# Prefetching expert 1's first two down-projection chunks during the mixer, with the weight ring, SBUF layout and DMA scratch adjusted to make room

A Trainium2 kernel in raw Bass, reviewed for correctness before it was run.

## The reference

~~~python
import math
import jax, jax.numpy as jnp
from jax import lax
import numpy as np
D_MODEL = 1024
BATCH = 1
SEQ = 512
DEPTH = 1
HEAD_DIM = 64
HEADS_PER_GROUP = 4
DILATION_GROUPS = ((128, 1), (512, 4), (2048, 16))
N_GROUPS = len(DILATION_GROUPS)
N_ATTN_HEADS = N_GROUPS * HEADS_PER_GROUP
ATTN_WIDTH = N_ATTN_HEADS * HEAD_DIM
ATTN_OUT_WIDTH = HEADS_PER_GROUP * HEAD_DIM
QUERY_BLOCK = 128
CONV_WIDTH = D_MODEL // 2
CONV_KERNEL = 31
N_BRANCHES = 2
SPLIT_POINTS = (ATTN_WIDTH, 2 * ATTN_WIDTH, 3 * ATTN_WIDTH, 3 * ATTN_WIDTH + 2 * CONV_WIDTH)
IN_COLS = 3 * ATTN_WIDTH + 2 * CONV_WIDTH + N_BRANCHES * D_MODEL
N_BUCKETS = 32
MAX_DISTANCE = 2048
N_EXPERTS = 16
N_EXPERT_GROUPS = 4
EXPERTS_PER_GROUP = N_EXPERTS // N_EXPERT_GROUPS
TOP_K = 2
D_FF_EXPERT = D_MODEL
MOE_BLOCK = 128
ALPHA = (2 * DEPTH) ** 0.25
BETA = (8 * DEPTH) ** -0.25
LN_EPS = 1e-5
kernel_name = "hybrid_dilated_attn_conformer_grouped_moe_deepnorm"
def layer_norm(x, g, b):
    xf = x.astype(jnp.float32)
    mu = xf.mean(-1, keepdims=True)
    var = jnp.square(xf - mu).mean(-1, keepdims=True)
    y = (xf - mu) * lax.rsqrt(var + LN_EPS) * g.astype(jnp.float32) + b.astype(jnp.float32)
    return y.astype(x.dtype)
def t5_bucket(dist):
    max_exact = N_BUCKETS // 2
    n = jnp.maximum(dist, 0)
    nf = jnp.maximum(n, 1).astype(jnp.float32)
    large = max_exact + (jnp.log(nf / max_exact) / math.log(MAX_DISTANCE / max_exact)
                         * (N_BUCKETS - max_exact)).astype(jnp.int32)
    large = jnp.minimum(large, N_BUCKETS - 1)
    return jnp.where(n < max_exact, n, large)
def dilated_group_attention(q, k, v, rel_bias, window, dilation):
    B, S, H, dh = q.shape
    r = dilation
    L = S // r
    W = window // r
    bq = math.gcd(L, QUERY_BLOCK)
    nb = L // bq
    bk = bq + W
    qb = q.reshape(B, nb, bq, r, H, dh)
    pad = ((0, 0), (W, 0), (0, 0), (0, 0), (0, 0))
    kp = jnp.pad(k.reshape(B, L, r, H, dh), pad)
    vp = jnp.pad(v.reshape(B, L, r, H, dh), pad)
    kidx = jnp.arange(nb)[:, None] * bq + jnp.arange(bk)[None, :]
    kb = kp[:, kidx]
    vb = vp[:, kidx]
    qi = jnp.arange(bq)[:, None]
    kj = jnp.arange(bk)[None, :]
    dist = qi + W - kj
    key_pos = (jnp.arange(nb) * bq)[:, None, None] + kj[None] - W
    valid = (dist >= 0) & (dist <= W) & (key_pos >= 0)
    bias = jnp.moveaxis(rel_bias[t5_bucket(dist * r)], -1, 0)
    s = jnp.einsum('bnqchd,bnkchd->bnchqk', qb, kb).astype(jnp.float32) * (dh ** -0.5)
    s = s + bias.astype(jnp.float32)
    s = jnp.where(valid[None, :, None, None], s, -jnp.inf)
    m = s.max(-1, keepdims=True)
    p = jnp.exp(s - m)
    den = p.sum(-1)
    o = jnp.einsum('bnchqk,bnkchd->bnqchd', p / den[..., None], vb.astype(jnp.float32))
    o = o.reshape(B, S, H, dh)
    lse = m[..., 0] + jnp.log(den)
    lse = jnp.transpose(lse, (0, 1, 4, 2, 3)).reshape(B, S, H)
    return o, lse
def conformer_conv(u, conv_w, conv_b, ln_g, ln_b, w_out):
    a, gate = jnp.split(u, 2, axis=-1)
    h = a * jax.nn.sigmoid(gate)
    h = lax.conv_general_dilated(h, conv_w[:, None, :], window_strides=(1,),
                                 padding=[(CONV_KERNEL - 1, 0)],
                                 dimension_numbers=('NWC', 'WIO', 'NWC'),
                                 feature_group_count=CONV_WIDTH) + conv_b
    h = jax.nn.silu(layer_norm(h, ln_g, ln_b))
    return h @ w_out
def gated_mixer(x, w_in, rel_bias, conv_w, conv_b, conv_ln_g, conv_ln_b, w_attn_out, w_conv_out, w_o):
    B, S, _ = x.shape
    proj = x @ w_in
    q, k, v, u, g = jnp.split(proj, list(SPLIT_POINTS), axis=-1)
    q = q.reshape(B, S, N_ATTN_HEADS, HEAD_DIM)
    k = k.reshape(B, S, N_ATTN_HEADS, HEAD_DIM)
    v = v.reshape(B, S, N_ATTN_HEADS, HEAD_DIM)
    outs, lses = [], []
    for gi, (window, dilation) in enumerate(DILATION_GROUPS):
        hs = slice(gi * HEADS_PER_GROUP, (gi + 1) * HEADS_PER_GROUP)
        o, lse = dilated_group_attention(q[:, :, hs], k[:, :, hs], v[:, :, hs],
                                         rel_bias[:, hs], window, dilation)
        outs.append(o)
        lses.append(lse)
    mix_w = jax.nn.softmax(jnp.stack(lses), axis=0)
    attn = jnp.einsum('gbsh,gbshd->bshd', mix_w, jnp.stack(outs))
    attn = attn.reshape(B, S, ATTN_OUT_WIDTH).astype(x.dtype)
    attn_branch = attn @ w_attn_out
    conv_branch = conformer_conv(u, conv_w, conv_b, conv_ln_g, conv_ln_b, w_conv_out)
    gates = jax.nn.sigmoid(g.astype(jnp.float32)).astype(x.dtype).reshape(B, S, N_BRANCHES, D_MODEL)
    merged = gates[:, :, 0] * attn_branch + gates[:, :, 1] * conv_branch
    return merged @ w_o
def grouped_moe(x2d, router_w, w_gu, w_dn):
    N, D = x2d.shape
    probs = jax.nn.softmax((x2d @ router_w).astype(jnp.float32), axis=-1)
    grp = probs.reshape(N, N_EXPERT_GROUPS, EXPERTS_PER_GROUP)
    group_score = lax.top_k(grp, TOP_K)[0].sum(-1)
    g_sel = jnp.argmax(group_score, axis=-1)
    in_group = jnp.take_along_axis(grp, g_sel[:, None, None], axis=1)[:, 0]
    top_vals, top_local = lax.top_k(in_group, TOP_K)
    expert_idx = g_sel[:, None] * EXPERTS_PER_GROUP + top_local
    gate_w = top_vals / top_vals.sum(-1, keepdims=True)
    n_slots = N * TOP_K
    e_flat = expert_idx.reshape(-1).astype(jnp.int32)
    tok = jnp.arange(n_slots) // TOP_K
    counts = jnp.zeros((N_EXPERTS,), jnp.int32).at[e_flat].add(1)
    padded = (counts + MOE_BLOCK - 1) // MOE_BLOCK * MOE_BLOCK
    pad_end = jnp.cumsum(padded)
    pad_start = pad_end - padded
    cnt_start = jnp.cumsum(counts) - counts
    order = jnp.argsort(e_flat, stable=True)
    sorted_e = e_flat[order]
    rank = jnp.arange(n_slots) - cnt_start[sorted_e]
    dest = jnp.zeros((n_slots,), jnp.int32).at[order].set((pad_start[sorted_e] + rank).astype(jnp.int32))
    n_blocks = -(-(n_slots + N_EXPERTS * (MOE_BLOCK - 1)) // MOE_BLOCK)
    buf = jnp.zeros((n_blocks * MOE_BLOCK, D), x2d.dtype).at[dest].set(x2d[tok])
    block_e = jnp.minimum(jnp.searchsorted(pad_end, jnp.arange(n_blocks) * MOE_BLOCK, side='right'),
                          N_EXPERTS - 1)
    def expert_block(args):
        xb, e = args
        a, b = jnp.split(xb @ w_gu[e], 2, axis=-1)
        return (jax.nn.silu(a) * b) @ w_dn[e]
    y_buf = lax.map(expert_block, (buf.reshape(n_blocks, MOE_BLOCK, D), block_e)).reshape(-1, D)
    y_slots = y_buf[dest].reshape(N, TOP_K, D)
    return jnp.einsum('nk,nkd->nd', gate_w.astype(x2d.dtype), y_slots)
def setup_inputs(seed: int = 0) -> dict:
    key = jax.random.key(seed)
    ks = jax.random.split(key, 18)
    f32 = jnp.float32
    def nrm(k, shape, fan_in, scale=1.0):
        return jax.random.normal(k, shape, f32) * (scale * fan_in ** -0.5)
    def gain(k, shape):
        return 1.0 + 0.02 * jax.random.normal(k, shape, f32)
    def small(k, shape):
        return 0.02 * jax.random.normal(k, shape, f32)
    x = jax.random.normal(ks[0], (BATCH, SEQ, D_MODEL), f32)
    w_in = nrm(ks[1], (DEPTH, D_MODEL, IN_COLS), D_MODEL)
    w_in = w_in.at[..., 2 * ATTN_WIDTH:3 * ATTN_WIDTH].multiply(BETA)
    return {
        "x": x,
        "w_in": w_in,
        "w_attn_out": nrm(ks[2], (DEPTH, ATTN_OUT_WIDTH, D_MODEL), ATTN_OUT_WIDTH),
        "w_conv_out": nrm(ks[3], (DEPTH, CONV_WIDTH, D_MODEL), CONV_WIDTH),
        "w_o": nrm(ks[4], (DEPTH, D_MODEL, D_MODEL), D_MODEL, BETA),
        "conv_w": nrm(ks[5], (DEPTH, CONV_KERNEL, CONV_WIDTH), CONV_KERNEL),
        "conv_b": small(ks[6], (DEPTH, CONV_WIDTH)),
        "conv_ln_g": gain(ks[7], (DEPTH, CONV_WIDTH)),
        "conv_ln_b": small(ks[8], (DEPTH, CONV_WIDTH)),
        "ln_mix_g": gain(ks[9], (DEPTH, D_MODEL)),
        "ln_mix_b": small(ks[10], (DEPTH, D_MODEL)),
        "expert_w_gate_up": nrm(ks[11], (DEPTH, N_EXPERTS, D_MODEL, 2 * D_FF_EXPERT), D_MODEL, BETA),
        "expert_w_down": nrm(ks[12], (DEPTH, N_EXPERTS, D_FF_EXPERT, D_MODEL), D_FF_EXPERT, BETA),
        "ln_ffn_g": gain(ks[13], (DEPTH, D_MODEL)),
        "ln_ffn_b": small(ks[14], (DEPTH, D_MODEL)),
        "router_w": nrm(ks[15], (D_MODEL, N_EXPERTS), D_MODEL),
        "rel_bias": 0.5 * jax.random.normal(ks[16], (N_BUCKETS, N_ATTN_HEADS), f32),
    }
def reference(x, w_in, w_attn_out, w_conv_out, w_o, conv_w, conv_b, conv_ln_g, conv_ln_b,
              ln_mix_g, ln_mix_b, expert_w_gate_up, expert_w_down, ln_ffn_g, ln_ffn_b,
              router_w, rel_bias):
    B, S, D = x.shape
    for l in range(DEPTH):
        h = gated_mixer(x, w_in[l], rel_bias, conv_w[l], conv_b[l], conv_ln_g[l], conv_ln_b[l],
                        w_attn_out[l], w_conv_out[l], w_o[l])
        x = layer_norm(ALPHA * x + h, ln_mix_g[l], ln_mix_b[l])
        m = grouped_moe(x.reshape(B * S, D), router_w, expert_w_gate_up[l], expert_w_down[l])
        x = layer_norm(ALPHA * x + m.reshape(B, S, D), ln_ffn_g[l], ln_ffn_b[l])
    return x
_drawn_inputs = setup_inputs
def setup_inputs(seed=0):
    import zlib
    import numpy as np
    out = dict(_drawn_inputs(seed))
    spreads = {}
    factors = {'conv_b': 6.404,
     'conv_ln_g': 25.363,
     'conv_ln_b': 64.631,
     'ln_ffn_g': 20.876,
     'ln_ffn_b': 21.752,
     'rel_bias': 20.761,
     'ln_mix_b': 2.702,
     'w_attn_out': 3.86}
    for name, (base, spread) in spreads.items():
        noise = np.random.default_rng([zlib.crc32(name.encode()), seed]).standard_normal(out[name].shape)
        drawn = base * np.exp(spread * noise) if base else spread * noise
        out[name] = __import__('jax').numpy.asarray(drawn.astype(out[name].dtype))
    for name, factor in factors.items():
        out[name] = (out[name] * factor).astype(out[name].dtype)
    return out
~~~

## The kernel before

This version passed the check below.

Parts that the change does not touch are left out, as marked.

~~~python
from contextlib import ExitStack
import math
import numpy as np
import concourse.bass as bass
from concourse import mybir
F32 = mybir.dt.float32
F32R = mybir.dt.float32r
I32 = mybir.dt.int32
ALU = mybir.AluOpType
ACT = mybir.ActivationFunctionType
AX = mybir.AxisListType
P = 128
D = 1024
S = 512
NT = S // P
KT = D // P
HD = 64
NG = 3
DIL = (1, 4, 16)
HPG = 4
GW = HPG * HD
AW = NG * GW
CW = D // 2
CT = CW // P
TAPS = 31
NBUCKET = 32
MAXDIST = 2048
NE = 16
EG = 4
FF = D
ALPHA = 2.0 ** 0.25
EPS = 1e-5
NEG = -1.0e30
GTW = 384
CH = 2048
CC = CH // KT
RM, HM = 3, 2
RE = 16
AHEAD = 4
LATER = 2
EARLY = (5, 7, 26, 27)
GU, DN = 8, 4
TAB = 32
MAXOV = TAB - 1 - NE
HALF = P // 2
STRIP = 32
STACK = 32 + HPG
PIECES = ((0, 1), (1, 2), (2, 4), (4, 6), (6, 8))
SHARE = (2, 3, 1, 1, 1, 4, 2, 6, 1, 3, 3, 3, 3, 3, 2, 2)
WIDE = 7
ROUTER_OPS = 20
BY_PLACE = (0, 1, WIDE, 5, 9, 10, 11, 12, 13, 6, 14, 15, 2, 3, 4, 8)
FIXED = NE - 1
SECOND = TAB - 1
SKIP = 8 * S
STEPS = [(i, half) for i in range(FIXED) for half in ((None,) if SHARE[i] <= 3 else (0, 1))]
EXTRA = len(STEPS) - FIXED
def strips_of(i):
    return SHARE[i] if isinstance(i, int) else SHARE[FIXED]
def slots_of(i):
    return STRIP * strips_of(i)
def ring_slot(p):
    return None if p in EARLY else (p - sum(q < p for q in EARLY)) % RE
def freed_by(p):
    return max(q for q in range(p) if ring_slot(q) == ring_slot(p))
def banks_of(j):
# ... lines 67 to 87 left out
GATE_AT, DOWN_AT, STATIC = chunk_places()
LATER_AT = GATE_AT[2] + GU
SPLIT = {GATE_AT[j] + c for j, (_, half) in enumerate(STEPS) if half is not None for c in range(gates(half))}
LATE = STATIC - 12 * FIXED
LATE_SLOTS = [ring_slot(STATIC - RE + k) for k in range(12)]
REST_SLOTS = [ring_slot(STATIC - DN + k) for k in range(DN)]
PRESUM = 2
LATE_BANK = 5
# ... lines 96 to 108 left out
CHUNKS = mixer_chunks()
NM = len(CHUNKS)
U_STEPS = range(0, 8)
QKV_STEPS = range(8, 26)
PAIR_STEPS = range(18, 22)
PAIR = 9
G1_STEPS = range(26, 34)
G0_STEPS = range(34, 42)
CONV_STEPS = range(42, 50)
ATTN_STEPS = range(50, 58)
UNITS = NG * NT
UNIT_STEP = [14 + u if u < 4 else 20 + u - 4 if u < 8 else 26 + u - 8 for u in range(UNITS)]
STEP_UNIT = {s: u for u, s in enumerate(UNIT_STEP)}
# ... lines 122 to 144 left out
CONV_PLAN = conv_plan()
STEP_END = [s for s in range(58) if chunk_of_step(s)[2]]
def tokens(row, g, i):
    return row[..., i * P:(i + 1) * P] if g == 0 else row[..., i::4]
def build(nc, x, w_attn_out, w_conv_out, w_o, ln_mix_g, ln_mix_b, expert_w_gate_up, expert_w_down,
# ... lines 150 to 152 left out
    with ctx:
        base = (nc.sbuf_base + 63) // 64 * 64
        KB = 1024
        def at(name, shape, dt, kb):
            return nc.alloc_sbuf_tensor_at(name, shape, dt, offset=base + int(kb * KB)).ap()
        def sem(name):
            return ctx.enter_context(nc.semaphore(name))
        xh = at("xh", [P, KT, S], F32R, 0)
        xl = at("xl", [P, KT, S], F32R, 16)
        raw_m = [at(f"raw_m{s}", [P, CH], F32, 32 + 8 * s) for s in range(RM)]
        hi_m = [at(f"hi_m{s}", [P, CH], F32R, 56 + 8 * s) for s in range(HM)]
        lo_m = [at(f"lo_m{s}", [P, CH], F32R, 72 + 8 * s) for s in range(HM)]
        qk = at("qk", [P, 2, 2, 2, S], F32, 88)
        sg0 = at("sg0", [P, KT, S], F32, 88)
        x1 = at("x1", [P, NT, D], F32, 88)
        vv = [at(f"vv{g}", [P, NT, GW], F32, (104, 108, 156)[g]) for g in range(NG)]
        bm = at("bm", [P, 2, 2, 2 * P], F32, 112)
        bm12 = at("bm12", [P, 2, 2, 2, P], F32, 116)
        sc = at("sc", [P, 2, 2, 2, 2 * P], F32, 120)
        glu = at("glu", [P, 2, S], F32, 120)
        aTh = at("aTh", [P, 2, S], F32R, 120)
        aTl = at("aTl", [P, 2, S], F32R, 124)
        pT = at("pT", [P, 2 * S], F32, 128)
        oT = at("oT", [P, NG, 2, S], F32, 132)
        sg1 = at("sg1", [P, KT, S], F32, 144)
        xr = at("xr", [P, KT, S], F32, 144)
        hg = at("hg", [P, CT, S + TAPS - 1], F32, 160)
        ctm = at("ctm", [P, NT, CW], F32, 160)
        cacc = at("cacc", [P, CT, S], F32, 168.5)
        ch = at("ch", [P, CT, S], F32R, 168.5)
        cl = at("cl", [P, CT, S], F32R, 176.5)
        lnm = at("lnm", [P, D], F32, 112)
        csil = at("csil", [P, 2, S], F32, 128)
        RAW_KB = (184.5, 160, 168.5, 176.5, 152, 40, 48, 32, 0, 16, 56, 72, 64, 80, 8, 24)
        raw_e = [at(f"raw_e{s}", [P, CH], F32, RAW_KB[s]) for s in range(RE)]
        raw_0 = at("raw_0", [P, CH], F32, 112)
        raw_1 = [at(f"raw_1{k}", [P, D], F32, (120, 148)[k]) for k in range(2)]
        gate_0 = at("gate_0", [P, CH], F32, 137)
        gate_1 = [at(f"gate_1{k}", [P, D], F32, (104, 124)[k]) for k in range(2)]
        xe = [at(f"xe{s}", [P, D], F32, (104, 108)[s]) for s in range(2)]
        xe2 = at("xe2", [HALF, D], F32, 112)
        ye2 = at("ye2", [HALF, D], F32, 112)
        ye = [at(f"ye{s}", [P, D], F32, (116, 120)[s]) for s in range(2)]
        pick = at("pick", [P, 512], F32, 192.5)
        zeros = at("zeros", [P, 512], F32, 192.5)
        last_pick = at("last_pick", [P, NT, P], F32, 192.5)
        ye_last = at("ye_last", [P, 512], F32, 120)
        pe_sel = at("pe_sel", [P, 2, NT, P], F32, 128)
        slot_sel = at("slot_sel", [P, NT, 2, P], F32, 128)
        entries = at("entries", [P, NT, 2, TAB, 3], F32, 132)
        table = at("table", [P, TAB, 3], F32, 132)
        holes = at("holes", [P, TAB, 2], F32, 132.5)
        wide = at("wide", [P, TAB, NE], F32, 132)
        wide2 = at("wide2", [P, TAB, NE], F32, 134)
        x1T = [at("x1T0", [P, D], F32, 128), at("x1T1", [P, D], F32, 132)]
        lgT = [at(f"lgT{s}", [P, P], F32, 136 + s / 2) for s in range(2)]
        strip = at("strip", [P, 3, 512], F32, 136)
        hT = [at(f"hT{s}", [P, 3, 4, 2, STRIP], F32, (142, 130)[s]) for s in range(2)]
        gate_diag = at("gate_diag", [P, 2, NT, P], F32, 112)
        xt_strip = [at(f"xt_strip{s}", [P, KT * (3, 6)[s] * STRIP], F32, (145, 124)[s]) for s in range(2)]
        yt = [at(f"yt{t}", [P, 2, D], F32, RAW_KB[REST_SLOTS[t]]) for t in range(NT)]
        ot = [at(f"ot{t}", [P, D], F32, 32 + 4 * t) for t in range(NT)]
        lnf = at("lnf", [P, 2, D], F32, RAW_KB[6])
        small = [194.5]
        def tiny(name, shape, dt=F32):
            n = int(np.prod(shape[1:])) * 4
            t = at(name, shape, dt, small[0])
            small[0] += (n + 31) // 32 * 32 / KB
            return t
        ident = tiny("ident", [P, P])
        upper = tiny("upper", [P, P])
        ones = tiny("ones", [P, P])
        iota = tiny("iota", [P, P])
        cwt = tiny("cwt", [P, CT, TAPS + 3])
        rw = tiny("rw", [P, KT, NE])
        cst = tiny("cst", [P, 128])
        nmx = tiny("nmx", [P, UNITS, HPG])
        den = tiny("den", [P, UNITS, HPG])
        rden = tiny("rden", [P, UNITS, HPG])
        lse = tiny("lse", [P, UNITS, HPG])
        stats = tiny("stats", [P, NT, 2, 6])
        mv = tiny("mv", [P, NT, 2])
        sd = tiny("sd", [P, NT, 1])
        nw = tiny("nw", [P, NT, 1])
        rstd = tiny("rstd", [P, NT, 1])
        spair = tiny("selpair", [HPG, 2, P])
        pr = tiny("pr", [P, NT, NE])
        prob = tiny("prob", [P, NT, NE])
        wins = tiny("wins", [P, NT, NE])
        t16b = wins
        pairs = tiny("pairs", [P, 2 * EG, 9])
        gsc = tiny("gsc", [P, NT, EG])
        gcd = tiny("gcd", [P, NT, EG])
        oh1 = tiny("oh1", [P, NT, NE])
        oh2 = tiny("oh2", [P, NT, NE])
        sel_cnt = tiny("sel", [P, NT + 1, NE])
        sel = sel_cnt[:, 0:NT]
        c4 = tiny("c4", [P, 8, NT])
        gwt = tiny("gwt", [P, 2, NT])
        vt = tiny("vt", [P, NT, 2])
        rank_cnt = tiny("rank_cnt", [P, NT + 1, NE])
        cnt = rank_cnt[:, NT]
        gb = tiny("gb", [P, 2, KT])
        rsum = tiny("rsum", [P, 2, NE])
        lshift = tiny("lshift", [P, NE])
        nmr = tiny("nmr", [P, NT, 1])
        warm = tiny("warm", [P, 1])
        scratch = tiny("scratch", [P, 2 * EG * 4 * 10])
        ex = scratch[:, 0:8 * NE].rearrange("p (a e) -> p a e", a=8)
        dest = scratch[:, 8 * NE:].rearrange("p (a t e) -> p a t e", a=3, t=NT)
        scores = scratch.rearrange("p (n e c) -> p n e c", e=4, c=10)
        signs = tiny("signs", [P, 4, 9])
        signs_j = tiny("signs_j", [P, 4, 9])
        dst4 = tiny("dst4", [P, 2, NT])
        slot_of = tiny("slot_of", [P, 2, NT])
        block_of = tiny("block_of", [P, 2, NT])
        rows = tiny("rows", [P, NT, 2, 3])
        etf = tiny("etf", [P, TAB + 1])
        eti = tiny("eti", [P, TAB + 1], I32)
        idf = tiny("idf", [P, 2])
        idz = tiny("idz", [P, 2])
        gidx = tiny("gidx", [P, 1], I32)
        sidx = tiny("sidx", [P, 1], I32)
        slots = tiny("slots", [P, 3 * TAB], I32)
        last_slots = tiny("last_slots", [P, 3], I32)
        last_at = tiny("last_at", [P, NT + 2])
        rwg = tiny("rwg", [P, KT, NE])
        lsT = at("lsT", [HPG, NG, S], F32, 112)
        lsR = at("lsR", [STACK, NG, S], F32R, 104)
        pairs_r = at("pairs_r", [STACK, 2, P], F32R, 110)
        mxT = at("mxT", [HPG, S], F32, 118)
        assert base + small[0] * KB <= nc.sbuf_usable_end, small
        ps = ctx.enter_context(nc.psum_tensor("ps", [P, 8, S], F32)).ap()
        x1n = nc.dram_tensor("x1n", [S, D], F32).ap()
        yd = nc.dram_tensor("yd", [2 * S, D], F32).ap()
        slotd = nc.dram_tensor("slotd", [P * TAB, 3], I32).ap()
        raw_in_m = [sem(f"raw_in_m{s}") for s in range(RM)]
        SHARED = {5: 1, 6: 2, 7: 0}
        raw_in = [raw_in_m[SHARED[s]] if s in SHARED else sem(f"raw_in{s}") for s in range(RE)]
        M_USES = [len(range(SHARED[s], NM, RM)) if s in SHARED else 0 for s in range(RE)]
        x_in = [sem(f"x_in{p}") for p in range(len(PIECES))]
        front_in = [sem(f"front_in{p}") for p in range(len(PIECES) - 1)]
        front_hi, front_lo = sem("front_hi"), sem("front_lo")
        hi_ready, lo_ready = sem("hi_ready"), sem("lo_ready")
        chunk_used = sem("chunk_used")
        token_in = [sem(f"token_in{t}") for t in range(NT)]
        sq_in, cw_in, ln_in, small_in = (sem(n) for n in ("sq_in", "cw_in", "ln_in", "small_in"))
        gate_in = [sem(f"gate_in{k}") for k in range(2)]
        cleared, ahead_in, yd_clear, last_in, last_ready = (
            sem(n) for n in ("cleared", "ahead_in", "yd_clear", "last_in", "last_ready"))
        xh_ready, xl_ready, bm_in = sem("xh_ready"), sem("xl_ready"), sem("bm_in")
        mix_split = sem("mix_split")
        proj_done, proj_evac, pair_used = sem("proj_done"), sem("proj_evac"), sem("pair_used")
        glu_sig, glu_done = sem("glu_sig"), sem("glu_done")
        conv_op = sem("conv_op")
        att_s, s_add, s_max, att_exp, r_den, att_p = (sem(n) for n in
                                                      ("att_s", "s_add", "s_max", "att_exp", "r_den", "att_p"))
        att_t, pt_evac, att_o, o_evac = sem("att_t"), sem("pt_evac"), sem("att_o"), sem("o_evac")
        ln_den, lse_ready, lse_T, mixv, mix_exp, mix_F, mixc, aT_sum, aT_hi, aT_ready = (
            sem(n) for n in ("ln_den", "lse_ready", "lse_T", "mixv", "mix_exp", "mix_F", "mixc", "aT_sum", "aT_hi",
                             "aT_ready"))
        cT_done, cstat, cnorm, cb_T, c_silu, c_hi, c_ready = (
            sem(n) for n in ("cT_done", "cstat", "cnorm", "cb_T", "c_silu", "c_hi", "c_ready"))
        sig1, sig0 = sem("sig1"), sem("sig0")
        mcv, mga, merged_sum, m_hi, m_ready = (sem(n) for n in ("mcv", "mga", "merged_sum", "m_hi", "m_ready"))
        xr_in, wo_done, wo_used, lnv, x1_ready = (
            sem(n) for n in ("xr_in", "wo_done", "wo_used", "lnv", "x1_ready"))
        z_half, x1_T, x1T_sb, logits, rv, r_exp, sel_ready, rank_mm, tables = (
            sem(n) for n in ("z_half", "x1_T", "x1T_sb", "logits", "rv", "r_exp", "sel_ready", "rank_mm", "tables"))
        newton, residual = sem("newton"), sem("residual")
        lg_strips, lg_sb = sem("lg_strips"), sem("lg_sb")
        ln1_scaled, ln1_gain = sem("ln1_scaled"), sem("ln1_gain")
        rwv, rw_sum, nmr_ready = sem("rwv"), sem("rw_sum"), sem("nmr_ready")
        row_T, row_sb, x1n_out = (sem(n) for n in ("row_T", "row_sb", "x1n_out"))
# ... lines 327 to 344 left out
        wgh_v = expert_w_gate_up.rearrange("a e (j k p) (t h c) -> (a e) h j p k t c", p=P, k=2, t=2, h=2)
        wdn_v = expert_w_down.rearrange("a e (c p k) n -> (a e) c p (k n)", p=P, k=2)
        x_v = x.rearrange("b (t p) d -> p (b t) d", p=P)
        out_v = out.rearrange("b (t p) d -> (b t) p d", p=P)
# ... lines 349 to 374 left out
        SUM_BANK = (6, 4, 0, 2)
        def last_piece(g, o):
# ... lines 377 to 379 left out
            return dst, src
        def landed(p):
            s = ring_slot(p)
            return 16 * (M_USES[s] + sum(1 + (q in SPLIT) for q in range(p + 1) if ring_slot(q) == s))
        block = ctx.enter_context(nc.Block())
        @block.sync
        def _(sp):
            def fetch(slot, src):
                sp.dma_start(raw_e[slot], src).then_inc(raw_in[slot], 16)
            def fetch_half(slot, src):
                dst = raw_e[slot].rearrange("p (k t c) -> p k t c", k=2, t=2)
                for k in range(2):
                    sp.dma_start(dst[:, k], src[:, k]).then_inc(raw_in[slot], 16)
            def gate_source(e, half, c):
                if isinstance(e, int):
# ... lines 395 to 398 left out
            def down_source(e, c):
                return wdn_v[e, c] if isinstance(e, int) else wdn_v[bass.ds(e, 1)].rearrange(
                    "a c p n -> (a c) p n")[c]
            def load(p, src):
                sp.wait_ge(chunk_used, freed_by(p) + 1)
                if p in SPLIT:
                    fetch_half(ring_slot(p), src)
                else:
                    fetch(ring_slot(p), src)
            def load_late(p, slot, src):
                sp.wait_ge(chunk_used, p - 11)
                fetch(slot, src)
            early = [wgu_v[0, c] for c in range(GU)] + [wgu_v[1, c] for c in range(GU)]
            early += [wdn_v[0, c] for c in range(DN - LATER)]
            def fetch_ring(slot):
                fetch(slot, early[[p for p in range(RE + AHEAD - LATER) if ring_slot(p) == slot][0]])
            first = in_tiles(raw_m[0], 0)
            for p, (k0, k1) in enumerate(PIECES):
                sp.dma_start(xr[:, k0:k1], x_columns[k0:k1].rearrange("k p s -> p k s")).then_inc(x_in[p], 16)
                sp.dma_start(first[:, k0:k1], mixer_source(0)[:, k0:k1]
                             ).then_inc(front_in[p] if p < len(front_in) else raw_in_m[0], 16)
            for n in range(1, NM):
                if n >= RM:
                    sp.wait_ge(lo_ready, n - RM + 1)
                if n == 2:
                    sp.dma_start(ident, c_square[0]).then_inc(sq_in, 16)
                if n == 12:
                    fetch_ring(0)
                if n == 23:
                    sp.wait_ge(cb_T, CT)
                    fetch_ring(1)
                elif n == NM - 1:
                    sp.wait_ge(proj_done, 50)
                    fetch_ring(2)
                    fetch_ring(3)
                sp.dma_start(in_tiles(raw_m[n % RM], n), mixer_source(n)).then_inc(raw_in_m[n % RM], 16)
            sp.wait_ge(m_ready, KT)
            fetch_ring(4)
            sp.dma_start(gate_0, early[EARLY[1]]).then_inc(gate_in[1], 16)
            sp.wait_ge(proj_done, 58)
            for k in range(2):
                sp.dma_start(gate_1[k], early[EARLY[0]][:, k * D:(k + 1) * D]).then_inc(gate_in[0], 16)
            sp.dma_start(raw_0, wdn_v[0, DN - LATER]).then_inc(ahead_in, 16)
            for k in range(2):
                sp.dma_start(raw_1[k], wdn_v[0, DN - 1, :, k * D:(k + 1) * D]).then_inc(ahead_in, 16)
            for slot in (5, 6, 7):
                sp.wait_ge(lo_ready, NM - 7 + slot)
                fetch_ring(slot)
            sp.wait_ge(wo_used, 2)
            for slot in (8, 9):
                fetch_ring(slot)
            sp.wait_ge(wo_used, 3)
            for slot in (10, 11):
                fetch_ring(slot)
            sp.wait_ge(wo_done, NT + 1)
            for slot in range(12, RE):
                fetch_ring(slot)
            sp.wait_ge(tables, 1)
            ids = [0, 1]
            for j in range(2, len(STEPS)):
                i, half = STEPS[j]
                if i == len(ids):
                    ids.append(sp.value_load(eti[0:1, i:i + 1], min_val=0, max_val=NE - 1))
                for c in range(gates(half)):
                    load(GATE_AT[j] + c, gate_source(ids[i], half, c))
                before, part = STEPS[j - 1]
                for c in range(downs(part)):
                    load(DOWN_AT[j - 1] + c, down_source(ids[before], DN // 2 * (part or 0) + c))
            sp.wait_ge(tables, 2)
            nblk = sp.value_load(eti[0:1, TAB:TAB + 1], min_val=0, max_val=MAXOV) + NE
            with sp.Fori(FIXED, nblk) as i:
                cur = sp.value_load(eti[0:1, bass.ds(i, 1)], min_val=0, max_val=NE - 1)
                prev = sp.value_load(eti[0:1, bass.ds(i - 1, 1)], min_val=0, max_val=NE - 1)
                for c in range(DN):
                    load_late(i * 12 + LATE + c, LATE_SLOTS[c], down_source(prev, c))
                for c in range(GU):
                    load_late(i * 12 + LATE + DN + c, LATE_SLOTS[DN + c], gate_source(cur, None, c))
            final = sp.value_load(eti[0:1, bass.ds(nblk - 1, 1)], min_val=0, max_val=NE - 1)
            def read_back(t):
                sp.dma_start(yt[t], yd_v[t]).then_inc(token_in[t], 16)
            for c in range(DN - 1):
                load_late(nblk * 12 + LATE + c, LATE_SLOTS[c], down_source(final, c))
            sp.wait_ge(y_out[0], FIXED // 2 * 16)
            sp.wait_ge(y_out[1], FIXED // 2 * 16)
            sp.wait_ge(y_late, (nblk - FIXED) * 16)
            sp.wait_ge(second, 32)
            read_back(0)
            load_late(nblk * 12 + LATE + DN - 1, LATE_SLOTS[DN - 1], down_source(final, DN - 1))
            read_back(1)
            sp.wait_ge(chunk_used, nblk * 12 + LATE)
            for j, v in enumerate((ln_ffn_g, ln_ffn_b)):
                sp.dma_start(lnf[:, j], bass.AP(v.tensor, 0, [[0, P], [1, D]])).then_inc(lnf_in, 16)
            for t in range(PRESUM, NT):
# ... lines 492 to 500 left out
        def _(pool):
# ... lines 502 to 518 left out
            pool.dma_start(x1, x_v).then_inc(xr_in, 16)
            pool.memset(xe[1], 0.0).then_inc(pool_set, 1)
            for t in range(NT):
                pool.wait_ge(ln1_scaled, t + 1)
                pool.dma_start(x1n_v[t], x1[:, t]).then_inc(x1n_out, 16)
            def fetch_rows(dst, index, table, done):
                pool.indirect_dma_start(dst, None, table, bass.IndirectOffsetOnAxis(index, 0),
                                        bounds_check=S - 1, oob_is_err=False).then_inc(done, 16)
            def store_rows(index, src, done):
                pool.indirect_dma_start(yd, bass.IndirectOffsetOnAxis(index, 0), src, None,
                                        bounds_check=2 * S - 1, oob_is_err=False).then_inc(done, 16)
            def gather(i):
                n = min(slots_of(i), P)
                if i >= 3:
                    pool.wait_ge(xe_T, i - 2)
                fetch_rows(xe[i % 2][0:n], slots[0:n, 3 * i:3 * i + 1], x1n, xe_in[i % 2] if i < FIXED else xe_late)
                if i == WIDE:
                    pool.wait_ge(chunk_used, LATER_AT + LATER)
# ... lines 537 to 552 left out
            pool.wait_ge(idv, 4)
            fetch_rows(xe[1], gidx, x1n, xe_in[1])
            pool.wait_ge(idv, 7)
            gather(2)
# ... lines 557 to 579 left out
            with pool.Fori(FIXED, nblk) as i:
# ... lines 581 to 584 left out
                pool.sem_inc(steps_begun, 1)
                fetch_rows(xe[1][0:HALF], gidx[0:HALF], x1n, xe_late)
                pool.sem_inc(steps_begun, 1)
                store_last(i - 1, (i - FIXED) * 2 + 2)
# ... lines 589 to 593 left out
        def _(pe):
            def with_hi(dst, a1, b1, a2, b2, first):
                pe.matmul(dst, a1, b1, start=first, stop=False)
                pe.matmul(dst, a2, b2, start=False, stop=False)
            def with_lo(dst, a, b, last):
                return pe.matmul(dst, a, b, start=False, stop=last)
            pe.wait_ge(pool_set, 1)
            for _ in range(10):
                pe.matmul(ps[:, 7, 0:P], ones, ones, start=True, stop=True)
            def first_chunk():
                h_, l_ = in_tiles(hi_m[0], 0), in_tiles(lo_m[0], 0)
                sides = [slice(c * P, (c + 1) * P) for c in range(2)]
                for p, (k0, k1) in enumerate(PIECES):
# ... lines 607 to 609 left out
                    for k in range(k0, k1):
                        for c, cols in enumerate(sides):
                            pe.matmul(ps[:, c], h_[:, k, cols], xh[:, k], start=(k == 0), stop=False)
                    pe.wait_ge(xl_ready, p + 1)
                    for k in range(k0, k1):
                        for c, cols in enumerate(sides):
                            pe.matmul(ps[:, c], h_[:, k, cols], xl[:, k], start=False, stop=False)
                    pe.wait_ge(lo_ready if last else front_lo, 1 if last else p + 1)
                    for k in range(k0, k1):
                        for c, cols in enumerate(sides):
                            mm = pe.matmul(ps[:, c], l_[:, k, cols], xh[:, k], start=False, stop=(k == KT - 1))
                            if k == KT - 1:
                                mm.then_inc(proj_done, 1)
# ... lines 623 to 866 left out
            pe.wait_ge(sel_ready, 1)
            pe.matmul(ps[:, 1, 0:(NT + 1) * NE], upper, sel_cnt.rearrange("p t e -> p (t e)"), start=True, stop=False,
                      skip_group_check=True)
            for t in range(NT):
                rest = NT - t
                mm = pe.matmul(ps[:, 1, (t + 1) * NE:(NT + 1) * NE].rearrange("p (t e) -> p t e", e=NE), ones,
                               sel[:, t].unsqueeze(1).to_broadcast([P, rest, NE]), start=False, stop=(rest == 1),
                               skip_group_check=True)
            mm.then_inc(rank_mm, 1)
# ... lines 876 to 894 left out
            def transpose_rows(i, done):
# ... lines 896 to 900 left out
                else:
                    pe.wait_ge(xe_late, (i - FIXED + 1) * 16)
                    pe.sem_inc(steps_begun, 1)
                src = xe[i % 2] if isinstance(i, int) else xe[1]
                for k in range(KT):
                    mm = pe.transpose(ps[:, 6 + k // 4, k % 4 * n:(k % 4 + 1) * n], src[0:n, k * P:(k + 1) * P],
# ... lines 907 to 972 left out
            def first_block():
# ... lines 974 to 979 left out
                for c in range(GU):
                    if c == 1:
                        turn_rows(3)
                    pe.wait_ge(row_sb, c + 5 if c else 4)
                    if c == EARLY[0]:
                        pe.wait_ge(gate_in[0], 32)
                        w = gate_1
                    elif c == EARLY[1]:
                        pe.wait_ge(gate_in[1], 16)
                        w = [gate_0]
                    else:
                        pe.wait_ge(raw_in[ring_slot(c)], landed(c))
                        w = [raw_e[ring_slot(c)]]
                    gate_chunk(0, c, w, rows_of(0), gate_bank(0))
                    if c == GU - 2:
# ... lines 995 to 1003 left out
            def gate_up(j, between=None, behind=None):
# ... lines 1005 to 1008 left out
                for c in range(gates(half)):
                    p = GATE_AT[j] + c
                    slot = ring_slot(p)
                    pe.wait_ge(raw_in[slot], landed(p))
                    if half is None:
                        gate_chunk(i, c, [raw_e[slot]], rows_of(i), gate_bank(j))
                    else:
                        half_gate_chunk(i, c, raw_e[slot], rows_of(i), gate_bank(j))
                    if between is not None and c == 1:
                        between()
                if behind is not None:
                    behind()
                if half != 0 and i + 1 < FIXED:
                    transpose_rows(i + 1, j)
            def first_down():
                pe.wait_ge(hT_ready, 1)
                for c in range(DN - LATER):
                    p = DOWN_AT[0] + c
                    w = raw_e[ring_slot(p)]
                    pe.wait_ge(raw_in[ring_slot(p)], landed(p))
                    down_chunk(0, c, [w[:, 0:D], w[:, D:]], hT[0])
            def rest_of_first_down():
                pe.wait_ge(ahead_in, 48)
                down_chunk(0, DN - LATER, [raw_0[:, 0:D], raw_0[:, D:]], hT[0])
                down_chunk(0, DN - 1, raw_1, hT[0])
            def down(j):
                i, half = STEPS[j]
                pe.wait_ge(hT_ready, j + 1)
                if i > 0 and half != 1:
                    pe.wait_ge(ye_ready, i)
                for c in range(downs(half)):
                    p = DOWN_AT[j] + c
                    slot = ring_slot(p)
                    pe.wait_ge(raw_in[slot], landed(p))
                    parts = [raw_e[slot][:, 0:D], raw_e[slot][:, D:]]
                    if half is None:
                        down_chunk(i, c, parts, hT[j % 2])
                    else:
                        half_down_chunk(i, half, c, raw_e[slot], hT[j % 2])
                    if c == downs(half) - 2 and j + 2 < len(STEPS):
                        following, part = STEPS[j + 1]
                        transpose_hidden(j + 1, following if part == 0 else min(following + 1, FIXED - 1))
            USES = [M_USES[s] + sum(1 + (q in SPLIT) for q in range(STATIC) if ring_slot(q) == s)
                    for s in range(RE)]
            def late_gate_up(i):
                pe.wait_ge(xt_ready, i)
                pe.wait_ge(he_ready, i + EXTRA)
                for c in range(GU):
                    slot = LATE_SLOTS[DN + c]
                    pe.wait_ge(raw_in[slot], (i - FIXED + USES[slot] + 1) * 16)
                    gate_chunk(i, c, [raw_e[slot]], rows_of(i), gate_bank(i))
            def late_down_chunk(i, c):
                slot = LATE_SLOTS[c]
                pe.wait_ge(raw_in[slot], (i + 1 - FIXED + USES[slot] + 1) * 16)
                last_down_chunk(c, raw_e[slot], hT[0])
            def late_down(i):
                pe.wait_ge(hT_ready, i + EXTRA + 1)
                for c in range(DN):
                    late_down_chunk(i, c)
            first_block()
# ... lines 1069 to 1083 left out
            def add_residual(t, halves=(0, 1)):
                for half in halves:
                    pe.matmul(ps[:, SUM_BANK[t] + half], ident, x1[:, t, half * 512:(half + 1) * 512],
                              start=True, stop=False)
            def add_rows(t, rows, stationary):
                for half in range(2):
                    pe.matmul(ps[:, SUM_BANK[t] + half], stationary, rows[:, half * 512:(half + 1) * 512],
                              start=False, stop=False)
            def add_last(t):
                for half in range(2):
                    at_ = slice(half * HALF, (half + 1) * HALF)
                    pe.matmul(ps[:, SUM_BANK[t] + half], last_pick[at_, t], ye_last[at_], start=False, stop=True
                              ).then_inc(sum_ready, 1)
            pe.wait_ge(residual, NT)
# ... lines 1098 to 1117 left out
        def _(act):
# ... lines 1119 to 1343 left out
            for j in range(1, len(STEPS)):
# ... lines 1345 to 1349 left out
                if part != 0:
                    output(before, DOWN_AT[j - 1] + downs(part) if j > 1 else LATER_AT + LATER)
            act.wait_ge(tables, 2)
            nblk = act.value_load(eti[0:1, TAB:TAB + 1], min_val=0, max_val=MAXOV) + NE
# ... lines 1354 to 1372 left out
        def _(dve):
# ... lines 1374 to 1575 left out
            def sign_table():
# ... lines 1577 to 1579 left out
                j = cst[:, 1:4].unsqueeze(1).unsqueeze(2).to_broadcast(full)
                plus, minus = (v.rearrange("p e (i j) -> p e i j", i=3) for v in (signs, signs_j))
                link(dve.tensor_tensor(plus, e, i, ALU.is_equal))
                link(dve.tensor_tensor(minus, e, j, ALU.is_equal))
                link(dve.tensor_tensor(signs, signs, signs_j, ALU.subtract))
                link(dve.tensor_tensor(minus, i, j, ALU.is_lt))
                link(dve.tensor_tensor(signs, signs, signs_j, ALU.mult))
                link(dve.tensor_copy(scores[:, :, :, 9:10], cst[:, 0:4].unsqueeze(1).unsqueeze(3)
                                     .to_broadcast([P, 2 * EG, 4, 1])))
            def duels(vals, won):
# ... lines 1590 to 1594 left out
                link(dve.tensor_tensor(scores[:, 0:n, :, 0:9], pairs[:, 0:n].unsqueeze(2).to_broadcast([P, n, 4, 9]),
                                       signs.unsqueeze(1).to_broadcast([P, n, 4, 9]), ALU.mult))
                link(dve.tensor_reduce(won, scores[:, 0:n], AX.X, ALU.add))
            def token_duels(first, n):
# ... lines 1599 to 1663 left out
            SQ = [P, NE, NE]
# ... lines 1665 to 1725 left out
            def fill_slots():
                dve.wait_ge(chunk_used, EARLY[0] + 1)
                dve.memset(xe[0], 0.0).then_inc(idv, 1)
                dve.wait_ge(idx_mm, 2)
                link(dve.tensor_copy(table, ps[:, 2, 0:3 * TAB].rearrange("p (i c) -> p i c", c=3)))
# ... lines 1731 to 1760 left out
            def indices():
# ... lines 1762 to 1768 left out
                dve.tensor_copy(gidx, idf[:, 0:1]).then_inc(idv, 1)
            def two_banks(bank, parts=slice(0, P)):
                return ps[parts, bank:bank + 2].rearrange("p a c -> p (a c)")
            def multiply(j):
                n, bank = banks_of(j), gate_bank(j)
# ... lines 1774 to 1935 left out
    table = np.concatenate([np.asarray(rel_bias), np.full((1, NG * HPG), NEG, np.float32)])
    places, p = bias_places(), np.arange(P)[:, None]
    near = places[0][P - 1 - p + np.arange(2 * P)]
    tiles = [table[near, a + 2 * m] for a in range(2) for m in range(2)]
    for g in (1, 2):
        far = places[g][2 * P - 1 - p + np.arange(P)]
        tiles += [table[far, g * HPG + a + 2 * m] for a in range(2) for m in range(2)]
    return np.concatenate(tiles, axis=1)
def chunk_rows(w_in):
    by_tile = np.asarray(w_in)[0].reshape(KT, P, -1)
    chunks = []
    for kind, c in CHUNKS:
        if kind == "in":
            part = by_tile[:, :, c:c + CC]
        elif kind == "vpair":
            part = by_tile[4 * c:4 * c + 4, :, 2 * AW + GW:3 * AW]
        else:
            break
        chunks.append(part.transpose(1, 0, 2).reshape(P, CH))
    return np.stack(chunks)
_INS = ["x", "w_attn_out", "w_conv_out", "w_o", "ln_mix_g", "ln_mix_b", "expert_w_gate_up", "expert_w_down",
        "ln_ffn_g", "ln_ffn_b", "router_w"]
def kernel(**inputs):
    import concourse.bacc as bacc
    from concourse.bass_utils import run_bass_kernel_spmd
    nc = bacc.Bacc("TRN2", target_bir_lowering=False, num_devices=1)
    arrays, args = {}, []
    columns = np.stack([np.asarray(inputs[n]).reshape(KT, P).T for n in ("ln_mix_g", "ln_mix_b")], axis=1)
    taps = np.concatenate([np.asarray(inputs[n]).reshape(-1, CW) for n in ("conv_w", "conv_b", "conv_ln_g", "conv_ln_b")])
    laid_out = [("c_square", constants()), ("ln_mix_columns", columns),
                ("x_columns", np.asarray(inputs["x"])[0].T.reshape(KT, P, S)),
                ("w_in_chunks", chunk_rows(inputs["w_in"])),
                ("conv_columns", taps.reshape(TAPS + 3, CT, P).transpose(2, 1, 0)),
                ("bias_tiles", bias_rows(inputs["rel_bias"]))]
    for name, a in [(n, inputs[n]) for n in _INS] + laid_out:
        a = np.ascontiguousarray(a)
        arrays[f"in_{name}"] = a
        args.append(nc.dram_tensor(f"in_{name}", a.shape, mybir.dt.from_np(a.dtype), kind="ExternalInput").ap())
    args.append(nc.dram_tensor("out_0", (1, S, D), F32, kind="ExternalOutput").ap())
    build(nc, *args)
    r = run_bass_kernel_spmd(nc, [arrays], core_ids=[0])
    return r.results[0]["out_0"]
~~~

## The change

The change loads the first two down-projection chunks of the second expert (positions 28 and 29) into dedicated buffers, `down_0` and `down_1`, while the mixer still runs. Both positions join `EARLY`, so they leave the 16-slot weight ring and every later chunk moves back two ring slots. The space comes from a smaller dynamic DMA scratch, from moving `xe[1]` to the top of SBUF, and from placing `signs` and `signs_j` over the convolution taps. The tensor engine waits on two new semaphores, `down_in`, for these chunks.

~~~diff
--- before.py
+++ after.py
@@ -37,9 +37,9 @@
 RM, HM = 3, 2
 RE = 16
 AHEAD = 4
 LATER = 2
-EARLY = (5, 7, 26, 27)
+EARLY = (5, 7, 26, 27, 28, 29)
 GU, DN = 8, 4
 TAB = 32
 MAXOV = TAB - 1 - NE
 HALF = P // 2
@@ -188,9 +188,11 @@
         raw_0 = at("raw_0", [P, CH], F32, 112)
         raw_1 = [at(f"raw_1{k}", [P, D], F32, (120, 148)[k]) for k in range(2)]
         gate_0 = at("gate_0", [P, CH], F32, 137)
         gate_1 = [at(f"gate_1{k}", [P, D], F32, (104, 124)[k]) for k in range(2)]
-        xe = [at(f"xe{s}", [P, D], F32, (104, 108)[s]) for s in range(2)]
+        xe = [at(f"xe{s}", [P, D], F32, (104, 213.8125)[s]) for s in range(2)]
+        down_0 = at("down_0", [P, CH], F32, 205.8125)
+        down_1 = [at(f"down_1{k}", [P, D], F32, (108, 217.8125)[k]) for k in range(2)]
         xe2 = at("xe2", [HALF, D], F32, 112)
         ye2 = at("ye2", [HALF, D], F32, 112)
         ye = [at(f"ye{s}", [P, D], F32, (116, 120)[s]) for s in range(2)]
         pick = at("pick", [P, 512], F32, 192.5)
@@ -222,8 +224,10 @@
         ident = tiny("ident", [P, P])
         upper = tiny("upper", [P, P])
         ones = tiny("ones", [P, P])
         iota = tiny("iota", [P, P])
+        signs = at("signs", [P, 4, 9], F32, small[0])
+        signs_j = at("signs_j", [P, 4, 9], F32, small[0] + 0.25)
         cwt = tiny("cwt", [P, CT, TAPS + 3])
         rw = tiny("rw", [P, KT, NE])
         cst = tiny("cst", [P, 128])
         nmx = tiny("nmx", [P, UNITS, HPG])
@@ -260,10 +264,8 @@
         scratch = tiny("scratch", [P, 2 * EG * 4 * 10])
         ex = scratch[:, 0:8 * NE].rearrange("p (a e) -> p a e", a=8)
         dest = scratch[:, 8 * NE:].rearrange("p (a t e) -> p a t e", a=3, t=NT)
         scores = scratch.rearrange("p (n e c) -> p n e c", e=4, c=10)
-        signs = tiny("signs", [P, 4, 9])
-        signs_j = tiny("signs_j", [P, 4, 9])
         dst4 = tiny("dst4", [P, 2, NT])
         slot_of = tiny("slot_of", [P, 2, NT])
         block_of = tiny("block_of", [P, 2, NT])
         rows = tiny("rows", [P, NT, 2, 3])
@@ -280,9 +282,9 @@
         lsT = at("lsT", [HPG, NG, S], F32, 112)
         lsR = at("lsR", [STACK, NG, S], F32R, 104)
         pairs_r = at("pairs_r", [STACK, 2, P], F32R, 110)
         mxT = at("mxT", [HPG, S], F32, 118)
-        assert base + small[0] * KB <= nc.sbuf_usable_end, small
+        assert small[0] <= 205.8125 and base + 221.8125 * KB <= nc.sbuf_usable_end, small
         ps = ctx.enter_context(nc.psum_tensor("ps", [P, 8, S], F32)).ap()
         x1n = nc.dram_tensor("x1n", [S, D], F32).ap()
         yd = nc.dram_tensor("yd", [2 * S, D], F32).ap()
         slotd = nc.dram_tensor("slotd", [P * TAB, 3], I32).ap()
@@ -297,8 +299,9 @@
         chunk_used = sem("chunk_used")
         token_in = [sem(f"token_in{t}") for t in range(NT)]
         sq_in, cw_in, ln_in, small_in = (sem(n) for n in ("sq_in", "cw_in", "ln_in", "small_in"))
         gate_in = [sem(f"gate_in{k}") for k in range(2)]
+        down_in = [sem(f"down_in{k}") for k in range(2)]
         cleared, ahead_in, yd_clear, last_in, last_ready = (
             sem(n) for n in ("cleared", "ahead_in", "yd_clear", "last_in", "last_ready"))
         xh_ready, xl_ready, bm_in = sem("xh_ready"), sem("xl_ready"), sem("bm_in")
         mix_split = sem("mix_split")
@@ -423,8 +426,12 @@
                 if n == 2:
                     sp.dma_start(ident, c_square[0]).then_inc(sq_in, 16)
                 if n == 12:
                     fetch_ring(0)
+                if n == 16:
+                    sp.dma_start(down_0, wdn_v[1, 0]).then_inc(down_in[0], 16)
+                if n == 18:
+                    sp.dma_start(down_1[1], wdn_v[1, 1, :, D:]).then_inc(down_in[1], 16)
                 if n == 23:
                     sp.wait_ge(cb_T, CT)
                     fetch_ring(1)
                 elif n == NM - 1:
@@ -437,8 +444,9 @@
             sp.dma_start(gate_0, early[EARLY[1]]).then_inc(gate_in[1], 16)
             sp.wait_ge(proj_done, 58)
             for k in range(2):
                 sp.dma_start(gate_1[k], early[EARLY[0]][:, k * D:(k + 1) * D]).then_inc(gate_in[0], 16)
+            sp.dma_start(down_1[0], wdn_v[1, 1, :, 0:D]).then_inc(down_in[1], 16)
             sp.dma_start(raw_0, wdn_v[0, DN - LATER]).then_inc(ahead_in, 16)
             for k in range(2):
                 sp.dma_start(raw_1[k], wdn_v[0, DN - 1, :, k * D:(k + 1) * D]).then_inc(ahead_in, 16)
             for slot in (5, 6, 7):
@@ -462,8 +470,10 @@
                 for c in range(gates(half)):
                     load(GATE_AT[j] + c, gate_source(ids[i], half, c))
                 before, part = STEPS[j - 1]
                 for c in range(downs(part)):
+                    if DOWN_AT[j - 1] + c in EARLY:
+                        continue
                     load(DOWN_AT[j - 1] + c, down_source(ids[before], DN // 2 * (part or 0) + c))
             sp.wait_ge(tables, 2)
             nblk = sp.value_load(eti[0:1, TAB:TAB + 1], min_val=0, max_val=MAXOV) + NE
             with sp.Fori(FIXED, nblk) as i:
@@ -1038,10 +1048,14 @@
                     pe.wait_ge(ye_ready, i)
                 for c in range(downs(half)):
                     p = DOWN_AT[j] + c
                     slot = ring_slot(p)
-                    pe.wait_ge(raw_in[slot], landed(p))
-                    parts = [raw_e[slot][:, 0:D], raw_e[slot][:, D:]]
+                    if j == 1 and c < 2:
+                        pe.wait_ge(down_in[c], 16 * (c + 1))
+                        parts = down_1 if c else [down_0[:, 0:D], down_0[:, D:]]
+                    else:
+                        pe.wait_ge(raw_in[slot], landed(p))
+                        parts = [raw_e[slot][:, 0:D], raw_e[slot][:, D:]]
                     if half is None:
                         down_chunk(i, c, parts, hT[j % 2])
                     else:
                         half_down_chunk(i, half, c, raw_e[slot], hT[j % 2])
@@ -1957,9 +1971,9 @@
         "ln_ffn_g", "ln_ffn_b", "router_w"]
 def kernel(**inputs):
     import concourse.bacc as bacc
     from concourse.bass_utils import run_bass_kernel_spmd
-    nc = bacc.Bacc("TRN2", target_bir_lowering=False, num_devices=1)
+    nc = bacc.Bacc("TRN2", target_bir_lowering=False, num_devices=1, dynamic_dma_scratch_size=2048)
     arrays, args = {}, []
     columns = np.stack([np.asarray(inputs[n]).reshape(KT, P).T for n in ("ln_mix_g", "ln_mix_b")], axis=1)
     taps = np.concatenate([np.asarray(inputs[n]).reshape(-1, CW) for n in ("conv_w", "conv_b", "conv_ln_g", "conv_ln_b")])
     laid_out = [("c_square", constants()), ("ln_mix_columns", columns),
~~~

## The check

The check is the build for the chip, then a run in the instruction-level simulator with its race detector on. The run must end, and the outputs must be finite and agree with the reference within bounds. The ways it can end:

A. it passes
B. a data race: two accesses to the same memory (SBUF, PSUM or DRAM) that nothing orders, a PSUM bank conflict among them
C. a semaphore race: a wait that different increments can meet, or an increment or clear that is not ordered with a wait and can change what the wait sees
D. deadlock or hang: instructions wait on each other for ever, whether the build finds the cycle, the simulator stops, or the run times out
E. NaN or inf turns up in an output or on the way
F. wrong values: finite, but they differ from the reference by more than the check allows
G. a read of memory that was never written or still holds another tile's data, or an access out of bounds
H. the build refuses the kernel: no space, an operand or instruction that the hardware rules do not allow, or a check of the builder such as low-precision accumulation
I. the chip stops the program with an error

## The review, before the run

**Positions.** Gates of steps 0 and 1 take 0..15, and the first two down chunks of expert 0 take 16 and 17. Gates of step 2 take 18..25, and the two later down chunks take 26 and 27. So `DOWN_AT[1]` is 28, and `j == 1 and c < 2` names exactly the new `EARLY` entries. The SP loop skips the same two. Step 1 has `half` None because `SHARE[1]` is 3, so `raw_e[None]` is never indexed.

**New semaphores.** `down_in[0]` gets one increment of 16 and is awaited at 16. `down_in[1]` gets two, from `down_1[1]` and `down_1[0]`, and is awaited at 32. Safe.

**New buffers.** `down_0` (205.8125..213.8125), `xe[1]` (to 217.8125) and `down_1[1]` (to 221.8125) share bytes with nothing shown. `down_1[0]` at 108..112 takes the old `xe[1]` place over `vv1`, `lsR` and `pairs_r`. It is loaded after `sp.wait_ge(proj_done, 58)`, like `gate_1[0]` beside it. Looks safe.

**Space.** The tiny tiles sum to 11456 bytes, so `small[0]` ends at 205.6875, under 205.8125. The upper bound leaves about 2.2 KB for `base`, the 2048-byte scratch included, if usable SBUF ends at about 224 KB. This is tight but looks measured. A scratch of 2048 bytes for the Pool queue's descriptors is a smaller doubt.

**`signs` over `cwt`.** They use bytes 0..144 and 256..400 of a 544-byte tile. Safety depends on `sign_table` running after the last tap, gain or bias read. The call is not shown.

**Ring, static part.** Position 30 now maps to (30-6)%16 = 8. Its predecessor there is position 10, and `freed_by` and `landed` follow the formula. First loads are unchanged because positions below 18 see the same `EARLY` entries.

**Ring, tail.** This deserves the least trust. Experts 0..14 take 15*12 = 180 chunks, and the last four downs are outside the static part. So STATIC = 176 and LATE = -4.

Before the change:
- `LATE_SLOTS` start at (160-4)%16 = 12, giving 12..15, 0..7.
- `REST_SLOTS` start at (172-4)%16 = 8, giving 8..11.
- `yt[0..3]` lie at 0, 16, 56 and 72 KB.
- `lnf`, fixed at `RAW_KB[6]` = 48 KB, lies in a late gate slot. `sp.wait_ge(chunk_used, nblk * 12 + LATE)` protects it there.

After the change:
- `LATE_SLOTS` are 10..15, 0..5.
- `REST_SLOTS` are 6, 7, 8, 9.
- `yt[0]` is now `RAW_KB[6]`, so it occupies 48..56 KB. `lnf` is still `at("lnf", [P, 2, D], F32, RAW_KB[6])`, the same 8 KB in full.
- `yt[1]` at 32..40 KB also coincides with `ot[0]` and `ot[1]`, whose order rests on the final sums.

SP issues `read_back(0)`, which writes `yt[0]`. It then loads the last down chunk, issues `read_back(1)`, waits for `chunk_used >= nblk * 12 + LATE`, and starts the two `lnf` DMAs.

That wait counts the last gate chunks only. SP does not wait on `token_in[0]` before `lnf`, and no wait shows that `yt[0]` has been consumed. The Trainium skill's "DMA: Bandwidth & Descriptors" says one issuing queue does not order the writes of two DMAs, and that only the completion semaphore does. The two writes are therefore unordered.

The Vector engine reads `yt[0]` for the token sum after `token_in[0]`, past the gate chunks that `chunk_used` counts. The `lnf` write is unordered with that read as well. If `lnf` lands early, token rows are replaced by gain and bias. If the `yt[0]` write lands late, the final norm may read wrong parameters. The race detector should report this before values are compared.

**Numerics.** Unchanged: same weights, same order of accumulation.

Chances: A 4, B 84, C 1, D 2, E 1, F 3, G 1, H 4, I 0.

Forecast: B

## The result

The version failed with a data race.

~~~text
RaceCondition: Single-core race (core 0)
WRITE(lnf_141) without proper synchronization with prior op WRITE(yt0_133) that updates token_in0 to 16, but this WRITE only waited on token_in0 >= 0. Both are SDMA packets (numbered per (queue, engine) ring, over the whole run, in the order their producers registered them): prior is packets on HWDGE queue of SP (qSPDynamicHW) engines 0,1,2,3,4,5,6,7,8,9,10,11,12,13,14,15 (#248 on engine 0); current is packets on HWDGE queue of SP (qSPDynamicHW) engines 0,1,2,3,4,5,6,7,8,9,10,11,12,13,14,15 (#251 on engine 0): same ring (engine 0), but no packet from #248 up to (not including) #251 carries DMB [cut]
Prior Instruction I-1609 :  SP DMACopy wait:S[second]>=32 out=[dt.float32@yt0_133_set:[[2048, 128], [1, 2048]]] in=[dt.float32@yd_set:[[2048, 128], [1, 2048]]] queue=qSPDynamicHW mode=Copy oob_is_err=True cce_op=AluOpType.bypass single_packet=False ant_dge_precooked=True  update:S[token_in0]+=16
Current Instruction I-1622 :  SP DMACopy wait:S[chunk_used]>=R[SP_tmp_1619] out=[dt.float32@lnf_141_set:[[2048, 128], [1, 1024]]] in=[dt.float32@in_ln_ffn_g_set:[[0, 128], [1, 1024]]] queue=qSPDynamicHW mode=Copy oob_is_err=True cce_op=AluOpType.bypass single_packet=False ant_dge_precooked=True  update:S[lnf_in]+=16
~~~

## The repair

A later version passed the same check. Against the failing version:

~~~diff
--- before.py
+++ after.py
@@ -207,20 +207,20 @@
         wide = at("wide", [P, TAB, NE], F32, 132)
         wide2 = at("wide2", [P, TAB, NE], F32, 134)
         x1T = [at("x1T0", [P, D], F32, 128), at("x1T1", [P, D], F32, 132)]
         lgT = [at(f"lgT{s}", [P, P], F32, 136 + s / 2) for s in range(2)]
         strip = at("strip", [P, 3, 512], F32, 136)
         hT = [at(f"hT{s}", [P, 3, 4, 2, STRIP], F32, (142, 130)[s]) for s in range(2)]
         gate_diag = at("gate_diag", [P, 2, NT, P], F32, 112)
         xt_strip = [at(f"xt_strip{s}", [P, KT * (3, 6)[s] * STRIP], F32, (145, 124)[s]) for s in range(2)]
         yt = [at(f"yt{t}", [P, 2, D], F32, RAW_KB[REST_SLOTS[t]]) for t in range(NT)]
-        ot = [at(f"ot{t}", [P, D], F32, 32 + 4 * t) for t in range(NT)]
-        lnf = at("lnf", [P, 2, D], F32, RAW_KB[6])
+        ot = [at(f"ot{t}", [P, D], F32, RAW_KB[LATE_SLOTS[11 - t // 2 * 2]] + t % 2 * 4) for t in range(NT)]
+        lnf = at("lnf", [P, 2, D], F32, RAW_KB[LATE_SLOTS[10]])
         small = [194.5]
         def tiny(name, shape, dt=F32):
             n = int(np.prod(shape[1:])) * 4
             t = at(name, shape, dt, small[0])
             small[0] += (n + 31) // 32 * 32 / KB
             return t
         ident = tiny("ident", [P, P])
         upper = tiny("upper", [P, P])
         ones = tiny("ones", [P, P])
~~~

## Why

**The fault.** `EARLY` grew from four entries to six, so every chunk from position 30 on moved back two ring slots. Two final-phase buffers kept hard-coded addresses chosen for the old ring: `lnf = at("lnf", [P, 2, D], F32, RAW_KB[6])` and `ot`, at `32 + 4 * t`. The `yt` buffers move with the ring: `RAW_KB[REST_SLOTS[t]]`.

**The arithmetic.** `chunk_places()` is left out, but the SP code ahead of its `Fori` loop loads every fixed chunk except the last step's downs, at 12 chunks an expert. That gives STATIC = 15*12 - 4 = 176.

- Before: `ring_slot(172)` = (172-4)%16 = 8, so `REST_SLOTS` was 8..11 and `LATE_SLOTS` was 12..15, 0..7. Slot 6 was `LATE_SLOTS[10]`, a gate slot of the last block.
- After: (172-6)%16 = 6, so `REST_SLOTS` is 6..9 and `LATE_SLOTS` is 10..15, 0..5. `yt[0]` sits at `RAW_KB[6]` = 48 KB, exactly on `lnf`.

**The order of events on SP.**

1. `read_back(0)` writes `yt[0]` and raises `token_in[0]`.
2. The last down chunk is loaded.
3. `read_back(1)` is issued.
4. SP waits on `sp.wait_ge(chunk_used, nblk * 12 + LATE)`.
5. The gain is written into `lnf[:, 0]`.

The message's packets #248 and #251 on engine 0 fit this order, with two DMAs between them. The wait proves that the last block's gate chunks have been used, which was the right guard while `lnf` lay in a gate slot. It says nothing about the landing or reading of `yt[0]`. Hence "this WRITE only waited on token_in0 >= 0".

**The repair.** `lnf` moves to `RAW_KB[LATE_SLOTS[10]]`. With the new ring this is slot 4, 152..160 KB. With the old ring the same expression gives slot 6, so the repair restores the original intent.

Indices 4..11 of `LATE_SLOTS` hold gate chunks. The last block's gate positions end at nblk*12 + LATE - 1, so the existing `chunk_used` wait frees that slot. `lnf` no longer shares bytes with any `yt`. This cures the fault; it does not silence the check.

The `ot` line does not touch the reported pair. In the failing version `ot[0]` and `ot[1]` at 32..40 KB lay on `yt[1]`, which had moved to slot 7. The repair puts `ot` in `LATE_SLOTS[11]` and `LATE_SLOTS[9]`, at 40..48 and 176.5..184.5 KB, both late gate slots.

**What is cleared.** The repair changes nothing else, and the later version passed. So the new buffers, the `down_in` semaphores, `signs` over `cwt`, and the 2048-byte scratch are not faults under this check.

**What stays open.** The tool stopped at the first race. Whether the `ot`/`yt[1]` overlap would have failed alone depends on final-sum code that is left out, and the `lnf` line alone was not run. Only the write of the gain against the write of `yt[0]` was reported. A conflict with the read of `yt[0]` is likely but not shown.

## On a chip

Yes, it can do harm: the Trainium skill's "DMA: Bandwidth & Descriptors" says that DMAs on one queue start in order but their writes may finish out of order, and only the completion semaphore proves that data has landed. The gain could replace token rows in `yt[0]` before they are used, or late token rows could overwrite the gain, giving wrong outputs with no error. This rests on that page and the printed SP code; the code that reads `yt[0]` is left out, and no chip run is shown.

## The review in hindsight

The review was right. The deciding step was to recompute `REST_SLOTS` and `LATE_SLOTS` with six `EARLY` entries and turn the slots into addresses. That put `yt[0]` on 48..56 KB, where `lnf` was "still" fixed. It then asked what the old guard, `sp.wait_ge(chunk_used, nblk * 12 + LATE)`, actually counts, and found that it reaches the last gate chunks and no landing or use of `yt[0]`. The tool reported exactly that pair of writes.

It also saw that `yt[1]` had come to lie on `ot[0]` and `ot[1]`, but passed over it with "whose order rests on the final sums", which the printed lines do not establish. The repair moved `ot` too. Since the tool stopped at the first race, no run shows whether that overlap was a fault.

## What to carry to other kernels

When a change shifts a ring or slot mapping, recompute every buffer address derived from it and look for literal offsets or slot numbers chosen for the old mapping. A wait that guarded a shared region may still be present and satisfied, yet count the users of a slot that now lies elsewhere. Two DMAs on the SP queue that write the same bytes need a completion wait between them, and the reads of the first one's data by any compute engine must be ordered before the second too; issue order is not enough. Express a buffer that borrows a ring slot through the same table as the ring, so that both move together, and check again which wait frees that slot and what else lies at its address.
